# Two-layer transformer forward pass with sparse attention and product-key expert layers

A Trainium2 kernel in Tile, and a series of changes to it. Each change is traced through the code, then its result is given.

The kernel keeps the activations transposed in `self.xT` and runs two layers, each a token mixer followed by the `peer` expert layer, and then a final norm. Weights arrive by DMA through `feed`, whose `want` loads units into the ten `piece` slots ahead of use and, for units not listed as plain, cuts each into a high and a low F32R half that `mm3` multiplies as three products. In `peer`, a loop over 128 row units accumulates value products on TensorE into eight chunks held in four PSUM banks, while gathered tokens are handled beside it and the next layer's first units are cut near the end. Sums of squares for the next norm accumulate in `self.ss`, and `rms_rstd` turns them into `self.rstd` with one Newton step. Everything is written under `manual_schedule()`, while Tile supplies the semaphores and gives each tile a slot at its first write.

## The inputs

The reference program's inputs, by name, type and shape:

~~~text
x: float32 [1, 256, 1024]
c: float32 [1, 1024]
w_ada: float32 [2, 1024, 6144]
b_ada: float32 [2, 6144]
g_attn: float32 [2, 1024]
g_ffn: float32 [2, 1024]
w_in: float32 [2, 1024, 4888]
cmp_pe: float32 [2, 2, 32, 64]
cmp_w1: float32 [2, 2, 2048, 128]
cmp_w2: float32 [2, 2, 128, 64]
w_up_nsa: float32 [2, 512, 1024]
w_up_moba: float32 [2, 512, 1024]
w_out: float32 [2, 1024, 1024]
peer_wq: float32 [2, 1024, 2048]
peer_k1: float32 [2, 128, 128]
peer_k2: float32 [2, 128, 128]
peer_u: float32 [2, 16384, 1024]
peer_v: float32 [2, 16384, 1024]
g_final: float32 [1024]
~~~

## The kernel

This version passes the check below. Parts that the changes do not touch are left out, as marked.

~~~python
from itertools import chain
import numpy as np
import concourse.bacc as bacc
import concourse.bass as bass
import concourse.tile as tile
from concourse import mybir
from concourse.bass_utils import run_bass_kernel_spmd
F32 = mybir.dt.float32
F32R = mybir.dt.float32r
BF16 = mybir.dt.bfloat16
I32 = mybir.dt.int32
U32 = mybir.dt.uint32
AF = mybir.ActivationFunctionType
OP = mybir.AluOpType
AX = mybir.AxisListType
PSUM = bass.MemoryType.PSUM
D = 1024
SEQ = 256
DEPTH = 2
KC = 8
NT = 2
EPS = 1e-6
NEG = -1e30
SCALE = 0.125
NI = 128
PARTS = ((64, 2), (32, 4))
NG = sum(n for n, _ in PARTS)
ND = SEQ - NG
LOTS = NG
WIDE = 24576
NEXP = 128 * 128
W1 = 13
W2 = 8
UNIT = 1024
PIECES = 10
DEEP = 8
MD = 0
OD = 0
SD = (0, 1, 2)
QROW = 99
ROOMS = 14
AHEAD = QROW - (ROOMS * UNIT + ND - 1) // ND
F0 = 1
PAT = [(0, 2, 1), *[(1, 2, 1)] * 6]
FETCH_PACE = (0.8, 0.8)
SLACK = 1.5
BIAS = 1.2
T_Q = 2.7
T_U = 2.2
PLAN = "PDDD"
NOH = 4
ND_ = 3
NGB = 4
GE = 6
GP = 4
HAND = 9
CUTS = {NI - 6: 1, NI - 3: 2, NI - 2: 3}
V_PACE = (1.25, 8, 0.74)
BG = (1, 0.7)
N0 = 2
C01 = 0
C23 = 1
TH = 4
TL = 3
W4 = 4
CT = 2
SQ = 3
LATE = 0.3
U_W1 = 0
U_CMP = 4
U_KV = 8
U_NQ = 12
U_MQ = 16
U_MK = 20
U_MV = 24
U_GATE = 28
U_UP = 44
U_OUT = 52
U_WQ = 60
U_END = 76
C_ID, C_MASK, C_IOTA, C_COS, C_SIN, C_MC, C_M01, C_SELP, C_SELR, C_I50, C_STK, C_END = np.cumsum(
    [0, 128, 128, 128, 32, 32, 32, 32, 2, 8, 50, NG]).tolist()
V_C = 0
V_L = 8
V_LN = 48 + 8 + 8 + 32
V_GF = V_L + DEPTH * V_LN
V_END = V_GF + 8
S_W2K, S_W2V, S_K1, S_K2, S_NG, S_END = np.cumsum([0, 128, 64, 128, 128, 192]).tolist()
CAND_N = [16 // (a + 1) for a in range(8)]
CAND_OFF = np.cumsum([0] + CAND_N).tolist()
NCAND = CAND_OFF[-1] + 8
def ring_tiles():
    rooms = [*range(ROOMS), *[None] * DEEP]
    last, out = {}, {}
    for n in range(NI):
        while rooms and rooms[0] is not None and n > AHEAD + rooms[0] * UNIT // ND:
            rooms.pop(0)
        b = rooms.pop(0)
        rooms.append(b)
        if b is not None:
            out[n] = (b, last.get(b, -1))
            last[b] = n
    return out
class Build:
    def __init__(self, nc, tc, ctx, a, out):
        self.nc, self.tc, self.a, self.out = nc, tc, a, out
        pool = lambda name, bufs, **k: ctx.enter_context(tc.tile_pool(name=name, bufs=bufs, **k))
        self.cp = pool("const", 1)
        self.big = pool("big", 1)
        self.st = pool("stream", 1)
        self.wk = pool("work", 2)
        self.ps = pool("psum", 8, space=PSUM)
    def bank(self, dt=F32):
        return self.ps.tile([128, 512], dt, name="bank", tag="bank")
    def wide(self):
        return self.big.tile([128, WIDE], F32, name="wide", tag="wide", bufs=1)
    def side(self, dt):
        return self.big.tile([128, 8 * UNIT], dt, name="side", tag="side", bufs=1)
    def load_consts(self):
        nc, cp = self.nc, self.cp
        self.xT = cp.tile([128, KC, SEQ], F32, name="xT")
        self.vec = cp.tile([128, V_END], F32, name="vec")
        self.cst = cp.tile([128, C_END], F32, name="cst")
        self.mod = [cp.tile([128, 48], F32, name=f"mod{l}") for l in range(DEPTH)]
        self.small = [None] * DEPTH
        self.ones = cp.tile([128, 128], F32, name="ones")
        nc.gpsimd.memset(self.ones, 1.0)
        self.epst = cp.tile([128, 1], F32, name="epst")
        nc.gpsimd.memset(self.epst, EPS)
        self.epsd = cp.tile([1, 128], F32, name="epsd")
        nc.gpsimd.memset(self.epsd, EPS * D)
        self.bg = iter(())
        self.subs, self.put_off = [], False
        self.ss = None
        nc.sync.dma_start(self.vec, self.a["vec"])
        nc.sync.dma_start(self.cst, self.a["cst"])
        c = self.vec[:, V_C:V_C + 8]
        e = cp.tile([128, 8], F32, name="silu_e")
        nc.scalar.activation(e, c, AF.Exp, scale=-1.0)
        nc.vector.tensor_scalar(e, e, 1.0, None, op0=OP.add)
        nc.vector.reciprocal(e, e)
        self.sc = cp.tile([128, 8], F32, name="silu_c")
        nc.vector.tensor_mul(self.sc, c, e)
        self.load_sqrt()
        self.ident = self.cst[:, C_ID:C_ID + 128]
        self.iota = self.cst[:, C_IOTA:C_IOTA + 128]
        self.stack = self.cst[:, C_STK:C_STK + NG]
        nc.sync.dma_start(self.xT, self.a["xT"].rearrange("p (k t) -> p k t", k=KC))
        room = self.side(F32)
        self.begin = self.ada_steps(0, (1, 0), [room[:, i * UNIT:(i + 1) * UNIT] for i in range(8)], True)
        self.prepare(0)
        self.next[0](4, -1, most=0)
        next(self.begin)()
        self.S = self.layout_mixer(0)
        for s in self.silu_c():
            s()
        for k in range(KC):
            self.sum_sq(k)()
        for n in range(N0):
            next(self.begin)()
        self.rms_rstd()
        self.identb = cp.tile([128, 128], BF16, name="identb")
        nc.gpsimd.tensor_copy(self.identb, self.ident)
        self.iotab = cp.tile([1, 128], BF16, name="iotab")
        nc.gpsimd.tensor_copy(self.iotab, self.iota[0:1])
        w = 4 * ND_
        self.stepb = cp.tile([128, 128], BF16, name="stepb")
        nc.gpsimd.memset(self.stepb[:, :w], 0.0)
        nc.gpsimd.tensor_sub(self.stepb[:, w:], self.identb[:, w:], self.identb[:, :128 - w])
        self.onesb = cp.tile([1, 128], BF16, name="onesb")
        nc.gpsimd.memset(self.onesb, 1.0)
        self.maskb = cp.tile([128, 256], BF16, name="maskb")
        nc.gpsimd.memset(self.maskb[:, :128], 0.0)
        nc.gpsimd.tensor_copy(self.maskb[:, 128:], self.cst[:, C_MASK:C_MASK + 128])
    def first_norm(self):
        want = self.next[0]
        nc, m, v = self.nc, self.mod[0], self.vec[:, V_L:]
        def before(k, part):
            if part == 0:
                if k == C01:
                    want(0, 1, True, 0)
                if k == C23:
                    want(2, 1, True, 0)
                if 2 * k >= N0:
                    next(self.begin)()
            elif part == 1:
                if 2 * k + 1 >= N0:
                    next(self.begin)()
                nc.vector.tensor_scalar(gs[:, k:k + 1], m[:, 8 + k:9 + k], v[:, 8 + k:9 + k], 1.0, op0=OP.add, op1=OP.add)
                nc.vector.tensor_add(m[:, k:k + 1], m[:, k:k + 1], v[:, k:k + 1])
                nc.vector.tensor_mul(gs[:, k:k + 1], gs[:, k:k + 1], v[:, 48 + k:49 + k])
        gs = self.wk.tile([128, 8], F32, name="gs", tag="gs")
        self.norm_mod(0, 0, before, gs)
        self.load_small(0)
    def silu_c(self):
        nc = self.nc
        ds = {}
        def diag(h):
            ds[h] = []
            for j in range(4):
                if j % 2 == 0:
                    x = self.wk.tile([128, SEQ], F32, name="diag", tag="t2", bufs=3)
                ds[h].append(x[:, j % 2 * 128:j % 2 * 128 + 128])
                nc.vector.tensor_scalar(ds[h][j], self.ident, self.sc[:, 4 * h + j:4 * h + j + 1], None, op0=OP.mult)
        def spread(h):
            p = self.bank()
            for j in range(4):
                nc.tensor.matmul(p[:, j * 128:(j + 1) * 128], self.ones, ds[h][j], start=True, stop=True)
            nc.scalar.activation(self.S["silu"][:, h * 512:(h + 1) * 512], p, AF.Copy)
        for h in range(2):
            yield lambda h=h: diag(h)
            yield lambda h=h: spread(h)
    def load_sqrt(self):
        t = self.wk.tile([128, 1], F32, name="early", tag="early")
        self.nc.scalar.activation(t, self.epst, AF.Abs_reciprocal_sqrt)
    def ada_steps(self, l, parts, bufs, mixed=False):
        nc = self.nc
        todo = [s * 8 + j for s in parts for j in range(8)]
        if mixed:
            todo = [s * 8 + j for j in range(8) for s in parts]
        buf = lambda n: bufs[n % len(bufs)]
        def load(n):
            if n < len(todo):
                nc.sync.dma_start(buf(n), self.a["w_ada"][l, todo[n]])
        def step(n):
            u = todo[n]
            nc.vector.scalar_tensor_tensor(buf(n), buf(n), 1.0, self.S["silu"], op0=OP.mult, op1=OP.mult,
                                           accum_out=self.mod[l][:, u:u + 1])
            load(n + len(bufs))
            if u % 8 == 7 and not mixed:
                b = V_L + l * V_LN
                m = self.mod[l][:, u - 7:u + 1]
                nc.vector.tensor_add(m, m, self.vec[:, b + u - 7:b + u + 1])
        def first():
            for n in range(len(bufs)):
                load(n)
        yield first
        for n in range(len(todo)):
            yield lambda n=n: step(n)
    def tick(self):
        self.due += self.bg_pace
        if self.due >= 1:
            self.due -= 1
            s = next(self.bg, None)
            if s is not None:
                s()
    def sum_sq(self, k, lo=0, hi=SEQ, sq=None):
        if sq is None:
            sq = self.wk.tile([128, SEQ], F32, name="sq", tag="t2", bufs=3)[:, :hi - lo]
        self.nc.scalar.activation(sq, self.xT[:, k, lo:hi], AF.Square)
        return lambda: self.sum_chunk(sq, lo, hi, k)
    def sum_chunk(self, sq, lo, hi, k):
        if self.ss is None:
            self.ss = self.bank()
            self.nc.tensor.matmul(self.ss[:, :SEQ], self.epsd, self.ones[0:1, 0:1].to_broadcast([1, SEQ]), start=True,
                                  stop=False, skip_group_check=True)
        self.nc.tensor.matmul(self.ss[:, lo:hi], self.ones, sq, start=False, stop=k == KC - 1, skip_group_check=True)
    def busy(self, n):
        p = self.bank()
        for _ in range(n):
            self.nc.tensor.matmul(p, self.identb, self.maskb[:, None, :].to_broadcast([128, 2, 256]), start=True,
                                  stop=True)
    def rms_rstd(self, fill=0):
        nc = self.nc
        p, self.ss = self.ss[:, :SEQ], None
        r = self.rstd = self.wk.tile([128, SEQ], F32, name="rstd", tag="rstd", bufs=1)
        q = self.wk.tile([128, SEQ], F32, name="rms", tag="t2", bufs=3)
        nc.scalar.activation(r, p, AF.Abs_reciprocal_sqrt, scale=1.0 / D)
        nc.vector.tensor_mul(q, r, r)
        nc.vector.scalar_tensor_tensor(q, q, -0.5 / D, p, op0=OP.mult, op1=OP.mult)
        nc.vector.scalar_tensor_tensor(r, q, 1.5, r, op0=OP.add, op1=OP.mult)
        self.busy(fill)
    def norm_scale(self, l, which):
        g = self.vec[:, V_L + l * V_LN + 48 + 8 * which:][:, :8]
        self.gs = self.wk.tile([128, 8], F32, name="gs", tag="gs")
        self.nc.vector.scalar_tensor_tensor(self.gs, self.mod[l][:, 24 * which + 8:24 * which + 16], 1.0, g, op0=OP.add,
                                            op1=OP.mult)
    def norm_mod(self, l, which, before=None, gs=None):
        nc = self.nc
        m = self.mod[l][:, 24 * which:24 * which + 24]
        if not before:
            gs = self.gs
        hHL = [self.st.tile([128, KC // 2, 2, SEQ], F32R, name="hHL", tag="h", bufs=2) for _ in range(2)]
        self.h = [hHL[k // 4][:, k % 4] for k in range(KC)]
        if which:
            self.norm_whole(gs, m)
            return
        hs = {}
        by_pool = range(KC) if before else ()
        for k in range(KC + 1):
            if k < KC:
                if before and not k:
                    before(0, 0)
                    before(0, 1)
                if before and k + 1 < KC:
                    before(k + 1, 0)
                h = hs[k] = self.wk.tile([128, SEQ], F32, name="h", tag="t2", bufs=3)
                nc.vector.scalar_tensor_tensor(h, self.xT[:, k], gs[:, k:k + 1], self.rstd, op0=OP.mult, op1=OP.mult)
                if before and k + 1 < KC:
                    before(k + 1, 1)
                nc.scalar.activation(self.h[k][:, 0], h, AF.Identity, bias=m[:, k:k + 1])
                if k in by_pool:
                    nc.scalar.activation(h, h, AF.Identity, bias=m[:, k:k + 1])
                    nc.gpsimd.tensor_sub(self.h[k][:, 1], h, self.h[k][:, 0].bitcast(F32))
            if k and k - 1 not in by_pool:
                nc.vector.scalar_tensor_tensor(self.h[k - 1][:, 1], hs.pop(k - 1), m[:, k - 1:k],
                                               self.h[k - 1][:, 0].bitcast(F32), op0=OP.add, op1=OP.subtract)
    def norm_whole(self, gs, m):
        nc = self.nc
        self.whole = self.st.tile([128, KC, SEQ], F32, name="whole", tag="whole", bufs=1)
        for k in range(KC + 1):
            if k < KC:
                h = self.wk.tile([128, SEQ], F32, name="h", tag="t2", bufs=3)
                nc.vector.scalar_tensor_tensor(h, self.xT[:, k], gs[:, k:k + 1], self.rstd, op0=OP.mult, op1=OP.mult)
                nc.scalar.activation(self.h[k][:, 0], h, AF.Identity, bias=m[:, k:k + 1])
                nc.scalar.activation(self.whole[:, k], h, AF.Identity, bias=m[:, k:k + 1])
            if k:
                nc.vector.tensor_sub(self.h[k - 1][:, 1], self.whole[:, k - 1], self.h[k - 1][:, 0].bitcast(F32))
    def piece(self, dt):
        return self.st.tile([128, UNIT], dt, name="piece", tag="piece", bufs=PIECES)
    def raw(self):
        return self.piece(F32)
    def feed(self, srcs, early, plain=(), elsewhere=(), vec_share=lambda i: i % 2):
        nc = self.nc
        raws, Hs, Ls = early, {}, {}
        width = [x.shape[-1] for x in srcs]
        nxt = [0]
        loaded = set()
        def load(until, most):
            while nxt[0] < len(srcs) and (len(loaded) < most or nxt[0] <= until):
                i = nxt[0]
                nxt[0] += 1
                if i not in raws and i not in elsewhere:
                    raws[i] = self.raw()[:, :width[i]]
                    nc.sync.dma_start(raws[i], srcs[i])
                    loaded.add(i)
        def cut(i, pool):
            if i >= len(srcs) or i in Hs or i in plain:
                return
            Hs[i] = self.piece(F32R)[:, :width[i]]
            Ls[i] = self.piece(F32R)[:, :width[i]]
            nc.scalar.activation(Hs[i], raws[i], AF.Copy)
            eng = nc.gpsimd if pool or vec_share(i) else nc.vector
            self.subs.append(lambda: eng.tensor_sub(Ls[i], raws[i], Hs[i].bitcast(F32)))
            loaded.discard(i)
            if not self.put_off:
                self.flush()
        def want(i, ahead=2, pool=False, most=PIECES - 6):
            self.flush()
            loaded.difference_update([j for j in loaded if j < i])
            load(i + ahead, most)
            for j in range(i, i + ahead + 1):
                cut(j, pool)
                if j == i:
                    self.flush()
            return raws[i] if i in plain else (Hs.get(i), Ls.get(i))
        return want
    def flush(self):
        while self.subs:
            self.subs.pop(0)()
    def mm3(self, out, l, r, start, stop):
        mm = self.nc.tensor.matmul
        mm(out, l[0], r[0], start=start, stop=False, skip_group_check=True)
        mm(out, l[0], r[1], start=False, stop=False, skip_group_check=True)
        mm(out, l[1], r[0], start=False, stop=stop, skip_group_check=True)
    def proj_T(self, out, w, rhs=None, nk=KC, low_last=False):
        if low_last:
            for n, (a, b) in enumerate([(0, 0), (0, 1), (1, 0)]):
# ... lines 369 to 372 left out
        for k in range(nk):
            r = (self.h[k][:, 0], self.h[k][:, 1]) if rhs is None else [x[:, k] for x in rhs]
            self.mm3(out, [x[:, k] for x in w], r, k == 0, k == nk - 1)
    def proj_many(self, outs, ws):
        for k in range(KC):
            for out, w in zip(outs, ws):
                self.mm3(out, [x[:, k] for x in w], (self.h[k][:, 0], self.h[k][:, 1]), k == 0, k == KC - 1)
    def proj_tok(self, ps, w, i):
        for t in range(NT):
            for k in range(2):
                kk = i * 2 + k
                self.mm3(ps[t], [self.h[kk][:, c, t * 128:(t + 1) * 128] for c in range(2)],
                         [x[:, k * 512:(k + 1) * 512] for x in w], kk == 0, kk == KC - 1)
    def rope(self, src, t, n):
# ... lines 387 to 389 left out
        A, B = self.S["rope"]()
# ... lines 391 to 395 left out
    def flip4(self, src):
        p = self.bank()
        for j in range(4):
            self.nc.tensor.transpose(p[:, j * 128:(j + 1) * 128], src[:, j * 128:(j + 1) * 128], self.ident)
        return p.rearrange("p (j t) -> p j t", j=4)
    def put4(self, dst, p):
        nc = self.nc
        if len(dst.shape) == 4:
            nc.scalar.activation(dst[:64, 0], p[:64], AF.Copy)
            nc.vector.tensor_copy(dst[64:, 1], p[64:])
        else:
            nc.scalar.activation(dst, p, AF.Copy)
    def layout_mixer(self, l):
# ... lines 409 to 412 left out
        def take(sl, n):
            r = sl[:, off[0]:off[0] + n]
            off[0] += n
            return r
        def ring(views):
            n = [0]
            def nxt():
                n[0] += 1
                return views[n[0] % len(views)]
            return nxt
# ... lines 423 to 444 left out
        P = [take(sW, 1536) for _ in range(2)]
# ... lines 446 to 452 left out
    def softmax(self, sc, gates):
        nc, wk = self.nc, self.wk
        s0, s1 = sc
        mx = wk.tile([128, 2, 4], F32, name="mx", tag="mx")
        sm = wk.tile([128, 2, 4], F32, name="sm", tag="sm")
# ... lines 458 to 463 left out
        P = self.S["P"]()
# ... lines 465 to 491 left out
    def flip_probs(self, P):
        nc = self.nc
        ps = []
        for i in range(2):
            p = self.bank()
            for jj in range(2):
                for t in range(2):
                    nc.tensor.transpose(p[:, jj * 256 + t * 128:jj * 256 + t * 128 + 128],
                                        P[:, 2 * i + jj, t * 128:(t + 1) * 128], self.ident)
            ps.append(p.rearrange("p (j q) -> p j q", j=2))
        p = self.bank()
        for j in range(4):
            nc.tensor.transpose(p[:, j * 128:(j + 1) * 128], P[:, j, 256:], self.ident)
        ps.append(p.rearrange("p (j q) -> p j q", j=4))
        return ps
    def put_probs(self, ps):
        nc, PT = self.nc, self.S["PT"]
        nc.scalar.activation(PT[:, 0:2, :256], ps[0], AF.Copy)
        nc.vector.tensor_copy(PT[:, 2:4, :256], ps[1])
        nc.scalar.activation(PT[:, :, 256:], ps[2], AF.Copy)
    def values(self, hbs, tail=None):
        mm = lambda o, l, r, st, sp: self.nc.tensor.matmul(o, l, r, start=st, stop=sp, skip_group_check=True)
        PT = self.S["PT"]
        for j, (q, k, V, o, first) in enumerate(hbs):
            mm(o, V[0], PT[:, j, :256], first, False)
            mm(o[:, 128:], V[1], PT[:, j, 256:], False, tail is None and j == 3)
        if tail:
            mm(tail[0], tail[1], tail[2], False, True)
    def o_split(self, oH, oL, p):
        nc = self.nc
        nc.scalar.activation(oH, p, AF.Copy)
        nc.vector.tensor_sub(oL, p, oH.bitcast(F32))
    def layer_stream(self, l):
        W = self.a["W"][l]
        units = [*range(U_CMP, U_KV), "ng", *range(U_KV, U_MQ), *range(U_W1, U_CMP), *range(U_MQ, U_END)]
        srcs = [self.a["small"][l, :, S_NG:S_NG + 192] if u == "ng" else W[u] for u in units]
        pos = {u: i for i, u in enumerate(units)}
        pos["u"] = len(units)
        early = {}
        srcs += [self.a["uT"][l, i] for i in range(NI)]
        return self.feed(srcs, early, [*[pos[u] for u in range(U_W1, U_CMP)], *range(pos["u"], len(srcs))],
                         [pos["u"] + n for n in ring_tiles()], lambda i: i > pos[U_WQ] + 2 and self.on_pool(i)), pos, early, srcs
    def token_mixer(self, l, want, pos):
        nc, wk = self.nc, self.wk
        S = self.S
        z = self.side(F32R)
        S["o"] = z[:, :4096].rearrange("p (c j t) -> p c j t", c=2, j=8)
        S["y"] = z[:, 4096:8192].rearrange("p (c j t) -> p c j t", c=2, j=8)
        sm = self.small[l]
        chunk = lambda u: [x.rearrange("p (k n) -> p k n", k=KC) for x in want(pos[u])]
        late = []
        box = {}
        def defer(n, f):
            late.append([n, f])
        def slot(f=None, tick=True):
            if f is not None:
                f()
            if tick:
                self.tick()
            for x in late:
                x[0] -= 1
            while True:
                due = next((x for x in late if x[0] < 0), None)
                if due is None:
                    break
# ... lines 557 to 562 left out
        def blocks(kv, g, p):
            blk = p[:, :SEQ].rearrange("p (c m r) -> p c m r", c=16, m=8)
            for par in range(2):
                rows = slice(par * 64, par * 64 + 64)
                for mh in range(2):
                    nc.vector.tensor_tensor(
                        out=S["B"][rows, kv, mh * 8:mh * 8 + 8, g, 0:15],
                        in0=blk[rows, mh:mh + 15, :, par].rearrange("p c m -> p m c"),
                        in1=pe[rows, kv * 16 + mh * 8:kv * 16 + mh * 8 + 8][:, :, None].to_broadcast([64, 8, 15]),
                        op=OP.add)
        def cmp_units():
            ws = [[x.rearrange("p (k n) -> p k n", k=KC) for x in want(i, 3 - i, most=0)] for i in range(4)]
            want(3, 1, most=0)
            ps = [self.bank() for _ in range(4)]
            self.proj_many([p[:, :SEQ] for p in ps], ws)
            for i in range(4):
                defer(1, lambda i=i: blocks(i // 2, i % 2, ps[i]))
        def hid_unit(i):
            w1 = want(pos[U_W1 + i])
            if i == 0:
                box["hid"] = self.bank()
            ph, kv = box["hid"], i // 2
            for m in range(8):
                mm = 8 * (i % 2) + m
                nc.tensor.matmul(ph[:, kv * 32:kv * 32 + 32], w1[:, m * 128:(m + 1) * 128],
                                 S["B"][:, kv, mm].rearrange("p g c -> p (g c)"), start=(mm == 0), stop=(mm == 15))
        def hid_act():
            nc.scalar.activation(S["hid"].rearrange("p a g c -> p (a g c)"), box["hid"][:, :64], AF.Gelu_apprx_tanh)
            nc.vector.tensor_copy(S["VE"], S["hid"][:, 1][:, :, None, :].to_broadcast([128, 2, 4, 16]))
        def hid_out():
            p = box["kv"] = self.bank()
            nc.tensor.matmul(p[:, 0:32], sm[:, S_W2K:S_W2K + 128], S["hid"][:, 0].rearrange("p g c -> p (g c)"),
                             start=True, stop=True)
            nc.tensor.matmul(p[:, 64:128], S["VE"].rearrange("p g j c -> p (g j c)"), sm[:, S_W2V:S_W2V + 64],
                             start=True, stop=True)
        def hid_put():
            p = box["kv"]
            kp = p[:, 0:32].rearrange("p (g c) -> p g c", g=2)
            for e in range(2):
                nc.vector.tensor_scalar(S["KBD"][:, :, e, :], kp, selp[:, e:e + 1], None, op0=OP.mult)
            nc.vector.tensor_tensor(out=S["VBD"], in0=p[:, 64:128][:, None, :].to_broadcast([128, 8, 64]),
                                    in1=selr[:, :, None].to_broadcast([128, 8, 64]), op=OP.mult)
        def cmp_scores():
            p = box["cs"] = self.bank()
            for t in range(NT):
                for pr in range(4):
                    o = t * 128 + pr * 32
                    nc.tensor.matmul(p[:, o:o + 32], S["nqT"][:, pr, t * 128:(t + 1) * 128],
                                     S["KBD"][:, pr // 2].rearrange("p e c -> p (e c)"), start=True, stop=True)
        sc = S["csc"]
        mc = self.cst[:, C_MC:C_MC + 32].rearrange("p (t c) -> p t c", t=NT)
        m01 = self.cst[:, C_M01:C_M01 + 32].rearrange("p (t c) -> p t c", t=NT)
        cmx = wk.tile([128, NT, 8], F32, name="cmx", tag="cmx", bufs=1)
# ... lines 616 to 633 left out
        def cmp_flip():
            p = box["cf"] = self.bank()
            for t in range(NT):
                nc.tensor.transpose(p[:, t * 128:(t + 1) * 128], sc[:, t].rearrange("p h c -> p (h c)"), self.ident)
        def ng_unit():
# ... lines 639 to 641 left out
            def act():
                nc.scalar.activation(S["nge"][:24], p[:24, :SEQ], AF.Exp, scale=-1.0)
            def flip():
                p2 = box["ngp"] = self.bank()
                for t in range(NT):
                    nc.tensor.transpose(p2[:, t * 24:t * 24 + 24], S["nge"][:24, t * 128:(t + 1) * 128],
                                        self.ident[:24, :24])
            def put():
                g = wk.tile([128, 48], F32, name="gates", tag="gates", bufs=1)
                nc.vector.tensor_scalar(g, box["ngp"][:, :48], 1.0, None, op0=OP.add)
                nc.vector.reciprocal(g, g)
                S["gates"] = g.rearrange("p (t h b) -> p t h b", t=NT, h=8)
# ... lines 654 to 668 left out
            def flip():
                for dst, src in jobs:
                    out.append((dst, self.flip4(src)))
            def put():
                for dst, p in out:
                    self.put4(dst, p)
            defer(0, flip)
            defer(1, put)
        def keys(ps):
            jobs = []
            for t in range(NT):
                kd = S["qk"]().rearrange("p (h e d) -> p h e d", h=4, e=2)
                src = ps[t][:, :256].rearrange("p (h d) -> p h d", h=4)
                A, B = self.rope(src, t, 4)
# ... lines 683 to 688 left out
        def heads(raw_dst, rot_dst):
            def done(ps):
                jobs = []
                for t in range(NT):
                    src = ps[t].rearrange("p (h d) -> p h d", h=8)
                    x = S["qk"]().rearrange("p (h d) -> p h d", h=8)
                    A, B = self.rope(src, t, 8)
# ... lines 696 to 705 left out
        def plain_values(ps):
            for t in range(NT):
                nc.scalar.activation(S["vM"][:, t], ps[t], AF.Copy)
        def gate_unit(j):
            w = chunk(U_GATE + j)
            p = self.bank()
            self.proj_T(p[:, :SEQ], w)
            defer(1, lambda: nc.scalar.activation(S["gate"][:, j], p[:, :SEQ], AF.Tanh, scale=0.5))
# ... lines 714 to 722 left out
        def filler(n=1):
            for _ in range(n):
                slot(fill.pop(0) if fill else None)
# ... lines 726 to 773 left out
            def exps():
                st["P"] = next(st["steps"])
            def maxima():
                st["steps"] = self.softmax(st.pop("s"), groups[n][1]())
                next(st["steps"])
# ... lines 779 to 781 left out
        def middle(n):
            ps = self.flip_probs(state[n]["P"])
            defer(MD, lambda: self.put_probs(ps))
        def end(n):
            hbs, tail, outs = groups[n][0]()
            self.values(hbs, tail)
            def put():
                for j, p in outs:
                    self.o_split(S["o"][:, 0, j], S["o"][:, 1, j], p)
            defer(OD, put)
# ... lines 792 to 805 left out
        ga = wk.tile([128, 8], F32, name="ga", tag="ga")
# ... lines 807 to 831 left out
        def out_unit(j):
            w = chunk(U_OUT + j)
            p = self.bank()
            self.proj_T(p[:, :SEQ], w, [yy[:, 0], yy[:, 1]])
            out_put(j, p)
        def out_put(j, p):
            def add():
                nc.vector.scalar_tensor_tensor(self.xT[:, j], p[:, :SEQ], ga[:, j:j + 1], self.xT[:, j],
                                               op0=OP.mult, op1=OP.add)
                f = self.sum_sq(j)
                defer(0 if j == KC - 1 else 1, f)
            defer(0 if j == KC - 1 else 1, add)
# ... lines 844 to 856 left out
    def dve(self, us):
        self.tv = max(self.tv, self.now) + us
        return self.tv
    def pool(self, us):
        self.tp = max(self.tp, self.tv if us > 1.5 else 0.0, self.now) + us
        return self.tp
    def on_pool(self, i):
        a, b = max(self.tp, self.now) + 2.3, max(self.tv, self.now) + 1.14
        if a <= b + BIAS:
            self.tp = a
        else:
            self.tv = b
        return a <= b + BIAS
    def topk_steps(self, l, qT, Q, t, halves):
        nc, wk = self.nc, self.wk
        off = [0]
        def take(n):
            r = Q[:, off[0]:off[0] + n]
            off[0] += n
            return r
# ... lines 877 to 904 left out
        def scores(n):
# ... lines 906 to 911 left out
            return p
        def build(tab, dst, a0, hs):
            for a in range(a0, a0 + 4):
                n = CAND_N[a]
# ... lines 916 to 920 left out
        def index_tab(hs):
            for s in range(2):
                nc.vector.tensor_copy(idf[:, s, hs], idx[:, s, hs])
            nc.vector.tensor_scalar(idf[:, 0, hs], idf[:, 0, hs], 128.0, None, op0=OP.mult)
# ... lines 925 to 933 left out
        def pick(h):
            nc.vector.tensor_reduce(expt[:, h], ohs[h % 2], axis=AX.X, op=OP.add)
        g = srt[:, 256:].rearrange("p (h k) -> p h k", h=8)
        def gate_softmax():
            nc.vector.tensor_tensor(out=g, in0=top, in1=top[:, :, 0:1].to_broadcast([128, 8, 16]), op=OP.subtract)
            nc.scalar.activation(g, g, AF.Exp)
        def gate_norm():
            s = wk.tile([128, 8], F32, name="gsum", tag="gsum")
            nc.vector.tensor_reduce(s, g, axis=AX.X, op=OP.add)
            nc.vector.reciprocal(s, s)
            nc.vector.tensor_tensor(out=g, in0=g, in1=s[:, :, None].to_broadcast([128, 8, 16]), op=OP.mult)
# ... lines 945 to 976 left out
        def turn_rows(hs):
            p = ps[hs.start + 1] = self.bank()
            spread(expt, p, hs)
            done["r", hs.start] = self.now + 0.8
# ... lines 981 to 992 left out
        def level1(n, s):
            h = 2 * n
            top16([(val[:, s, h + e], idx[:, s, h + e], box[n][:, (2 * s + e) * 128:(2 * s + e + 1) * 128])
                   for e in range(2)], 128)
            if s == 0:
                ask(n + 1)
        def ask(n):
            if n < 4 and n not in box and self.q_done >= 4 * n + 4:
                box[n] = scores(n)
                done["s", n] = self.now + 1.5
                self.asked[t] = n == 3
        def mark(key, f):
            f()
            done[key] = self.dve(0.0)
        INF = 1e9
# ... lines 1008 to 1059 left out
        def join(a):
            n, per = PARTS[a]
            h2 = junk.rearrange("p (k s t) -> p k s t", k=KC, s=per)
            for k in range(KC):
                nc.vector.tensor_copy(h2[:, k], self.whole[:, k, None, starts[a]:starts[a] + n].to_broadcast([128, per, n]))
        def tokens(a, half):
            p = self.bank()
            for j in range(4):
                k = 4 * half + j
                nc.tensor.transpose(p[:, j * 128:(j + 1) * 128], junk[:, k * 128:(k + 1) * 128], self.ident)
            nc.scalar.activation(htok[a][:, half * 512:half * 512 + 512], p, AF.Copy)
        def dot(n, lot, a):
            nc.vector.scalar_tensor_tensor(junk, box[n], 1.0, htok[a], op0=OP.mult, op1=OP.mult,
                                           accum_out=dots[:, lot:lot + 1])
        def weigh():
            nc.scalar.activation(dots, dots, AF.Gelu_apprx_tanh)
            self.weighed = 1
        def gated():
            nc.vector.tensor_mul(dots, dots, self.ggate)
            self.weighed = 2
        begun = set()
        def axpy(n, lot, a):
            if a not in begun:
                begun.add(a)
                nc.vector.tensor_scalar(acc[a], box[n], dots[:, lot:lot + 1], None, op0=OP.mult)
            else:
                nc.vector.scalar_tensor_tensor(acc[a], box[n], dots[:, lot:lot + 1], acc[a], op0=OP.mult, op1=OP.add)
# ... lines 1087 to 1094 left out
        def step(n):
            pump()
            todo[n][2](n, todo[n][1], todo[n][4])
            free.append(box[n])
# ... lines 1099 to 1109 left out
    def peer(self, l, want, pos, early, then):
        nc, wk = self.nc, self.wk
        G, flat = self.side(F32), self.wide()
        A = flat[:, :NI * ND].rearrange("p (i t) -> p i t", i=NI)
        Q = flat[:, QROW * ND:NI * ND]
        qT = flat[:, NI * ND:NI * ND + 4096].rearrange("p (j t) -> p j t", j=16)
        tab = wk.tile([128, 2 * ND + 128 + 3 * LOTS], F32, name="routes", tag="routes", bufs=1)
# ... lines 1117 to 1129 left out
        END = (0.0, None, None)
        def head(x):
            if x not in heads:
                heads[x] = next(x, None)
            return heads[x]
        def route(force=False):
            for r in routes:
                s = head(r)
# ... lines 1138 to 1148 left out
        def finish():
            while route(True):
                pass
            assert all(self.routed)
        def gather():
            s = head(gathers)
            if s is None or not s[0]():
                return False
            del heads[gathers]
            self.dve(1.2)
            s[1]()
            return True
        def fill(pace, most):
            if self.rows:
                credit[0] = min(credit[0] + pace, 3.0)
# ... lines 1164 to 1196 left out
        more = [self.st.tile([128, 2, UNIT], F32, name="rows", tag="h", bufs=2) for _ in range(2)]
# ... lines 1198 to 1202 left out
        def differences(tb):
# ... lines 1204 to 1210 left out
            nc.tensor.matmul(v, self.low[:, t // 128], sel.to_broadcast([128, 4, 128]), start=False, stop=True,
                             skip_group_check=True)
        def begin(tb):
            if tb >= nb:
                return
            o2 = ohs[tb % NOH][:, 4:8].rearrange("p a n -> p (a n)")
            nc.scalar.activation(o2, diffs[tb % ND_], AF.Abs)
# ... lines 1218 to 1228 left out
        def spread_gates(tb):
            o1, o2 = oh.pop(0)
            p = gates[tb % NGB].rearrange("p (i t) -> p i t", t=4)
            for j in range(4):
                nc.tensor.matmul(p[:, :, j], o2[:, j], o1[:, j], start=True, stop=True, skip_group_check=True)
            return p
# ... lines 1235 to 1271 left out
        seen = wk.tile([128, 1], F32, name="seen", tag="seen", bufs=1)
# ... lines 1273 to 1275 left out
        for tb in range(nb):
            n = tb + NOH - 2
            if n < nb:
                oh.append(one_hots(n))
            if n + 2 < nb:
                differences(n + 2)
            if tb == 2:
                want(0, -1, most=PIECES - NOH)
                for n in range(4):
                    i = PIECES - NOH + n
                    ahead[i] = flat[:, NI * ND + n * UNIT:NI * ND + (n + 1) * UNIT]
                    nc.sync.dma_start(ahead[i], vsrc[i])
                for n in range(2):
# ... lines 1289 to 1291 left out
                self.pump()
            p = spread_gates(tb) if tb else first
            w = A[:, :, tb * 4:tb * 4 + 4]
            nc.vector.tensor_tensor(out=w, in0=w, in1=p, op=OP.mult)
        banks = [self.bank() for _ in range(4)]
        acc = [banks[k // 2][:, (k % 2) * SEQ:(k % 2) * SEQ + ND] for k in range(KC)]
        gate = self.mod[l][:, 40:48]
        squares = G[:, :KC * NG].rearrange("p (k t) -> p k t", k=KC)
        def add(k, lo, hi, x):
            nc.vector.scalar_tensor_tensor(self.xT[:, k, lo:hi], x, gate[:, k:k + 1], self.xT[:, k, lo:hi], op0=OP.mult,
                                           op1=OP.add)
        def gathered_part():
            at, col = SEQ, 0
            for a, (n, _) in enumerate(PARTS):
                p = self.bank()
                at -= n
                for k in range(KC):
                    nc.tensor.matmul(p[:, k * n:(k + 1) * n], self.gacc[a][:, k * 128:(k + 1) * 128],
                                     self.stack[:, col:col + n], start=True, stop=True, skip_group_check=True)
                for k in range(KC):
                    add(k, at, at + n, p[:, k * n:(k + 1) * n])
                col += n
            nc.scalar.activation(squares, self.xT[:, :, ND:], AF.Square)
        for i in range(NI):
            if i == NI - HAND:
                then([*[flat[:, NI * ND + n * UNIT:][:, :UNIT] for n in range(4)],
                      *[spare[:, n * UNIT:(n + 1) * UNIT] for n in range(2)]])
            if l + 1 < DEPTH and i in CUTS:
                self.next[0](0, CUTS[i], most=0)
            r = want(i, most=DEEP if i < NI - 8 else 4)
            for k in range(KC):
                nc.tensor.matmul(acc[k], r[:, k * 128:(k + 1) * 128], dst(i), start=i == 0 and k % 2 == 0, stop=i == NI - 1,
                                 skip_group_check=True)
            credit[0] = min(credit[0] + V_PACE[0 if i < V_PACE[1] else 2], 2.0)
            if credit[0] > 0 and head(gathers) is not None and V_PACE[1] <= i < NI - 9:
                nc.vector.tensor_copy(seen, ahead[max(ahead)][:, 0:1])
            while credit[0] > 0 and gather():
                credit[0] -= 1
            if i == NI - GE:
                while gather():
                    pass
            if i == NI - GP:
                gathered_part()
            if i == NI - 2:
                for k in range(KC):
                    self.sum_chunk(squares[:, k], ND, SEQ, k)
            if i == NI - SQ:
                self.load_sqrt()
        sums = []
        for k in range(KC):
            add(k, 0, ND, acc[k])
            sums.append(self.sum_sq(k, 0, ND, G[:, UNIT + k * ND:UNIT + (k + 1) * ND]))
            if k:
                sums.pop(0)()
        while sums:
            sums.pop(0)()
        if l + 1 < DEPTH:
            self.S = self.layout_mixer(l + 1)
        if l + 1 < DEPTH:
            self.norm_scale(l + 1, 0)
        self.rms_rstd(W2)
    def final(self):
        nc = self.nc
        y = self.side(F32)[:, :2048].rearrange("p (k t) -> p k t", k=KC)
        for k in range(KC):
            nc.vector.scalar_tensor_tensor(y[:, k], self.xT[:, k], self.vec[:, V_GF + k:V_GF + k + 1], self.rstd,
                                           op0=OP.mult, op1=OP.mult)
            if k % 2:
                nc.sync.dma_start(self.out[:, (k - 1) * SEQ:(k + 1) * SEQ], y[:, k - 1:k + 1].rearrange("p k t -> p (k t)"))
    def run(self):
        with self.tc.manual_schedule():
            self.load_consts()
            for l in range(DEPTH):
                self.layer(l)
            self.final()
    def prepare(self, l, rooms=()):
        if l == DEPTH:
            return
        self.small[l] = self.wk.tile([128, S_NG], F32, name="small", tag="small", bufs=1)
        self.tv = self.tp = self.now = 0.0
        self.next = self.layer_stream(l)
        for n, r in enumerate(rooms):
            self.next[2][n] = r[:, :self.next[3][n].shape[-1]]
            self.nc.sync.dma_start(self.next[2][n], self.next[3][n])
        if l:
            self.load_small(l)
    def load_small(self, l):
        self.nc.sync.dma_start(self.small[l], self.a["small"][l, :, :S_NG])
    def layer(self, l):
        want, pos, early, _ = self.next
        self.due, self.bg_pace = 0.0, BG[l]
        ada = self.S["ada"]
# ... lines 1384 to 1454 left out
def kernel(x, c, w_ada, b_ada, g_attn, g_ffn, w_in, cmp_pe, cmp_w1, cmp_w2, w_up_nsa, w_up_moba, w_out, peer_wq,
# ... lines 1456 to 1460 left out
    aps = {k: nc.dram_tensor(f"in_{k}_dram", v.shape, mybir.dt.from_np(v.dtype), kind="ExternalInput").ap()
           for k, v in arrs.items()}
    out = nc.dram_tensor("out_0_dram", (128, KC * SEQ), F32, kind="ExternalOutput").ap()
# ... lines 1464 to 1469 left out
~~~

## The check

Each version is built for the chip and then run in the instruction-level simulator with its race detector on. The run must end, and the outputs must be finite and agree with the reference within bounds. A version can fail by a data race (a PSUM bank conflict among them), a semaphore race, a deadlock, NaN or inf, wrong values, a read of memory that it has not written, or a refusal by the build. The simulator fills memory that was never written with NaN and refuses most reads of bytes that still belong to an earlier tile. Tile gives a tile its slot at its first write; tiles of one tag take their slots in the order in which the code first writes them, while other ready work may be reordered; a deadlock over slots is found when the kernel is built.

## Change 1, to the kernel above

~~~diff
--- before.py
+++ after.py
@@ -52,7 +52,8 @@
 ND_ = 3
 NGB = 4
 GE = 6
-GP = 4
+TAIL = 4
+GP = (1, 4)
 HAND = 9
 CUTS = {NI - 6: 1, NI - 3: 2, NI - 2: 3}
 V_PACE = (1.25, 8, 0.74)
@@ -127,8 +128,6 @@
         nc.gpsimd.memset(self.ones, 1.0)
         self.epst = cp.tile([128, 1], F32, name="epst")
         nc.gpsimd.memset(self.epst, EPS)
-        self.epsd = cp.tile([1, 128], F32, name="epsd")
-        nc.gpsimd.memset(self.epsd, EPS * D)
         self.bg = iter(())
         self.subs, self.put_off = [], False
         self.ss = None
@@ -251,10 +250,10 @@
         return lambda: self.sum_chunk(sq, lo, hi, k)
     def sum_chunk(self, sq, lo, hi, k):
         if self.ss is None:
-            self.ss = self.bank()
-            self.nc.tensor.matmul(self.ss[:, :SEQ], self.epsd, self.ones[0:1, 0:1].to_broadcast([1, SEQ]), start=True,
-                                  stop=False, skip_group_check=True)
-        self.nc.tensor.matmul(self.ss[:, lo:hi], self.ones, sq, start=False, stop=k == KC - 1, skip_group_check=True)
+            self.ss, start = self.bank(), True
+        else:
+            start = False
+        self.nc.tensor.matmul(self.ss[:, lo:hi], self.ones, sq, start=start, stop=k == KC - 1, skip_group_check=True)
     def busy(self, n):
         p = self.bank()
         for _ in range(n):
@@ -265,11 +264,12 @@
         p, self.ss = self.ss[:, :SEQ], None
         r = self.rstd = self.wk.tile([128, SEQ], F32, name="rstd", tag="rstd", bufs=1)
         q = self.wk.tile([128, SEQ], F32, name="rms", tag="t2", bufs=3)
-        nc.scalar.activation(r, p, AF.Abs_reciprocal_sqrt, scale=1.0 / D)
-        nc.vector.tensor_mul(q, r, r)
-        nc.vector.scalar_tensor_tensor(q, q, -0.5 / D, p, op0=OP.mult, op1=OP.mult)
+        nc.scalar.activation(r, p, AF.Abs_reciprocal_sqrt, bias=self.epst, scale=1.0 / D)
+        nc.vector.scalar_tensor_tensor(q, r, -0.5 / D, r, op0=OP.mult, op1=OP.mult)
+        nc.vector.scalar_tensor_tensor(q, p, EPS * D, q, op0=OP.add, op1=OP.mult)
         nc.vector.scalar_tensor_tensor(r, q, 1.5, r, op0=OP.add, op1=OP.mult)
-        self.busy(fill)
+        if fill:
+            self.busy(fill)
     def norm_scale(self, l, which):
         g = self.vec[:, V_L + l * V_LN + 48 + 8 * which:][:, :8]
         self.gs = self.wk.tile([128, 8], F32, name="gs", tag="gs")
@@ -1312,6 +1312,10 @@
                     add(k, at, at + n, p[:, k * n:(k + 1) * n])
                 col += n
             nc.scalar.activation(squares, self.xT[:, :, ND:], AF.Square)
+        def product(k, i, r):
+            nc.tensor.matmul(acc[k], r[:, k * 128:(k + 1) * 128], dst(i), start=i == 0 and k % 2 == 0, stop=i == NI - 1,
+                             skip_group_check=True)
+        tail = []
         for i in range(NI):
             if i == NI - HAND:
                 then([*[flat[:, NI * ND + n * UNIT:][:, :UNIT] for n in range(4)],
@@ -1319,9 +1323,9 @@
             if l + 1 < DEPTH and i in CUTS:
                 self.next[0](0, CUTS[i], most=0)
             r = want(i, most=DEEP if i < NI - 8 else 4)
-            for k in range(KC):
-                nc.tensor.matmul(acc[k], r[:, k * 128:(k + 1) * 128], dst(i), start=i == 0 and k % 2 == 0, stop=i == NI - 1,
-                                 skip_group_check=True)
+            tail.append((i, r))
+            for k in range(KC if i < NI - TAIL else 0):
+                product(k, *tail.pop() if k == KC - 1 else tail[-1])
             credit[0] = min(credit[0] + V_PACE[0 if i < V_PACE[1] else 2], 2.0)
             if credit[0] > 0 and head(gathers) is not None and V_PACE[1] <= i < NI - 9:
                 nc.vector.tensor_copy(seen, ahead[max(ahead)][:, 0:1])
@@ -1330,19 +1334,21 @@
             if i == NI - GE:
                 while gather():
                     pass
-            if i == NI - GP:
-                gathered_part()
-            if i == NI - 2:
-                for k in range(KC):
-                    self.sum_chunk(squares[:, k], ND, SEQ, k)
             if i == NI - SQ:
                 self.load_sqrt()
         sums = []
         for k in range(KC):
+            for i, r in tail:
+                product(k, i, r)
             add(k, 0, ND, acc[k])
             sums.append(self.sum_sq(k, 0, ND, G[:, UNIT + k * ND:UNIT + (k + 1) * ND]))
             if k:
                 sums.pop(0)()
+            if k == GP[0]:
+                gathered_part()
+            if k == GP[1]:
+                for j in range(KC):
+                    self.sum_chunk(squares[:, j], ND, SEQ, j)
         while sums:
             sums.pop(0)()
         if l + 1 < DEPTH:
~~~

The change defers the value products of the last four row units to a per-chunk loop after the row loop, moves `gathered_part` and its sums there, and moves epsilon from `sum_chunk` into `rms_rstd`. Two things are to be checked: whether the `piece` slots suffice for the units held in `tail` beside the next layer's cuts, and whether one `start=True` in `sum_chunk` serves both column ranges of `self.ss`.

`CUTS` cuts next-layer units 0 and 1 at i = 122, unit 2 at 125 and unit 3 at 126. Each `cut` writes two `piece` tiles; the raws lie in rooms handed to `then`. `want` loads row unit 127 at i = 124, and `TAIL = 4` leaves units 124 to 127 in `tail`. When unit 3 is cut, six cut tiles and four row units hold all ten slots.

`Hs[3]` therefore waits on ScalarE for unit 124, whose last reader is `product(7, 124, r)`. Ahead of it on TensorE stands `sum_chunk` for chunk 0, popped at k = 1. That matmul reads the square which `sum_sq` queues on ScalarE behind `Hs[3]`. Under `manual_schedule()` ScalarE and TensorE each keep their instructions in program order, so the circle closes. The next `wide` waits too, because unit 3's room lies in `flat`.

In `sum_chunk`, the first matmul covers columns 0:160 on all 128 partitions. By the Trainium skill's page "PSUM — Partial Sum Buffer" it clears the whole bank's written bits, so columns 160:256 would start by overwriting. That place holds; the slots do not.

Verdict: it deadlocks.

Result: the version deadlocked.

~~~text
DeadlockException: Deadlock detected!
Tile wide_7890 (needed by I-7891, InstMemset from kernel.py::432) is waiting for a slot of tag 'wide' (without tag= or offset=, a tile's tag is its name) of pool 'big' (bufs=1); all of that tag's slots are held by wide_2692.
Tile piece_7786 (needed by I-7788, InstActivation from kernel.py::342) is waiting for a slot of tag 'piece' (without tag= or offset=, a tile's tag is its name) of pool 'stream' (bufs=10); all of that tag's slots are held by piece_7694, piece_7706, piece_7724, piece_7753, piece_7754, piece_7757, piece_7758, piece_7778, piece_7780, piece_7781.
If the tiles on a line above must be live at the same time, raise bufs= for their tag or give some of them another tag.
  line 1470, in kernel: with tile.TileContext(nc) as tc, ExitStack() as ctx:
~~~

## Change 2, to the kernel above

~~~diff
--- before.py
+++ after.py
@@ -52,7 +52,8 @@
 ND_ = 3
 NGB = 4
 GE = 6
-GP = 4
+TAIL = 2
+GP = (1, 4)
 HAND = 9
 CUTS = {NI - 6: 1, NI - 3: 2, NI - 2: 3}
 V_PACE = (1.25, 8, 0.74)
@@ -127,8 +128,6 @@
         nc.gpsimd.memset(self.ones, 1.0)
         self.epst = cp.tile([128, 1], F32, name="epst")
         nc.gpsimd.memset(self.epst, EPS)
-        self.epsd = cp.tile([1, 128], F32, name="epsd")
-        nc.gpsimd.memset(self.epsd, EPS * D)
         self.bg = iter(())
         self.subs, self.put_off = [], False
         self.ss = None
@@ -251,10 +250,10 @@
         return lambda: self.sum_chunk(sq, lo, hi, k)
     def sum_chunk(self, sq, lo, hi, k):
         if self.ss is None:
-            self.ss = self.bank()
-            self.nc.tensor.matmul(self.ss[:, :SEQ], self.epsd, self.ones[0:1, 0:1].to_broadcast([1, SEQ]), start=True,
-                                  stop=False, skip_group_check=True)
-        self.nc.tensor.matmul(self.ss[:, lo:hi], self.ones, sq, start=False, stop=k == KC - 1, skip_group_check=True)
+            self.ss, start = self.bank(), True
+        else:
+            start = False
+        self.nc.tensor.matmul(self.ss[:, lo:hi], self.ones, sq, start=start, stop=k == KC - 1, skip_group_check=True)
     def busy(self, n):
         p = self.bank()
         for _ in range(n):
@@ -265,11 +264,12 @@
         p, self.ss = self.ss[:, :SEQ], None
         r = self.rstd = self.wk.tile([128, SEQ], F32, name="rstd", tag="rstd", bufs=1)
         q = self.wk.tile([128, SEQ], F32, name="rms", tag="t2", bufs=3)
-        nc.scalar.activation(r, p, AF.Abs_reciprocal_sqrt, scale=1.0 / D)
-        nc.vector.tensor_mul(q, r, r)
-        nc.vector.scalar_tensor_tensor(q, q, -0.5 / D, p, op0=OP.mult, op1=OP.mult)
+        nc.scalar.activation(r, p, AF.Abs_reciprocal_sqrt, bias=self.epst, scale=1.0 / D)
+        nc.vector.scalar_tensor_tensor(q, r, -0.5 / D, r, op0=OP.mult, op1=OP.mult)
+        nc.vector.scalar_tensor_tensor(q, p, EPS * D, q, op0=OP.add, op1=OP.mult)
         nc.vector.scalar_tensor_tensor(r, q, 1.5, r, op0=OP.add, op1=OP.mult)
-        self.busy(fill)
+        if fill:
+            self.busy(fill)
     def norm_scale(self, l, which):
         g = self.vec[:, V_L + l * V_LN + 48 + 8 * which:][:, :8]
         self.gs = self.wk.tile([128, 8], F32, name="gs", tag="gs")
@@ -1312,6 +1312,10 @@
                     add(k, at, at + n, p[:, k * n:(k + 1) * n])
                 col += n
             nc.scalar.activation(squares, self.xT[:, :, ND:], AF.Square)
+        def product(k, i, r):
+            nc.tensor.matmul(acc[k], r[:, k * 128:(k + 1) * 128], dst(i), start=i == 0 and k % 2 == 0, stop=i == NI - 1,
+                             skip_group_check=True)
+        tail = []
         for i in range(NI):
             if i == NI - HAND:
                 then([*[flat[:, NI * ND + n * UNIT:][:, :UNIT] for n in range(4)],
@@ -1330,19 +1334,21 @@
             if i == NI - GE:
                 while gather():
                     pass
-            if i == NI - GP:
-                gathered_part()
-            if i == NI - 2:
-                for k in range(KC):
-                    self.sum_chunk(squares[:, k], ND, SEQ, k)
             if i == NI - SQ:
                 self.load_sqrt()
         sums = []
         for k in range(KC):
+            for i, r in tail:
+                product(k, i, r)
             add(k, 0, ND, acc[k])
             sums.append(self.sum_sq(k, 0, ND, G[:, UNIT + k * ND:UNIT + (k + 1) * ND]))
             if k:
                 sums.pop(0)()
+            if k == GP[0]:
+                gathered_part()
+            if k == GP[1]:
+                for j in range(KC):
+                    self.sum_chunk(squares[:, j], ND, SEQ, j)
         while sums:
             sums.pop(0)()
         if l + 1 < DEPTH:
~~~

The change moves epsilon from `sum_chunk` into `rms_rstd`, moves `gathered_part` and its sums into the closing chunk loop, and adds `product` and a `tail` list while keeping the old product loop. Two things are to be checked: whether every product reaches `acc[k]` exactly once with `tail` as filled, and whether the first `sum_chunk`'s `start=True` leaves the other columns of `self.ss` to be overwritten, then accumulated.

The row loop keeps its own `nc.tensor.matmul(acc[k], ...)` for i = 0 to 127 and k = 0 to 7, which is 1024 products, with `start` at i = 0 on even k and `stop` at i = 127. Its body never touches `tail`, so `for i, r in tail:` makes no trip and `product` is not called. Every product is issued once, ahead of `add(k, 0, ND, acc[k])`.

At k = 1 the popped `sum_chunk` opens `self.ss` over columns 0:160 with `start=True`. `self.ones` gives 128 output partitions, and the Trainium skill's page "PSUM — Partial Sum Buffer" states that such a matmul clears the bits of the whole bank in the quadrants it writes. At k = 4 the sums over 160:256 follow: j = 0 overwrites and j = 1 to 7 add.

`gathered_part` fills `squares` at k = 1, in columns 0:768 of `G`, apart from the others at 1024:2304. Banks come to 4 + 1 + 2 = 7 of 8. `bias=self.epst` and `EPS * D` in `rms_rstd` supply the term that the seed added.

Verdict: it passes the check.

Result: the version passed the check.

## Change 3, on top of change 2

~~~diff
--- before.py
+++ after.py
@@ -1323,9 +1323,9 @@
             if l + 1 < DEPTH and i in CUTS:
                 self.next[0](0, CUTS[i], most=0)
             r = want(i, most=DEEP if i < NI - 8 else 4)
-            for k in range(KC):
-                nc.tensor.matmul(acc[k], r[:, k * 128:(k + 1) * 128], dst(i), start=i == 0 and k % 2 == 0, stop=i == NI - 1,
-                                 skip_group_check=True)
+            tail.append((i, r))
+            for k in range(KC if i < NI - TAIL else 0):
+                product(k, *tail.pop() if k == KC - 1 else tail[-1])
             credit[0] = min(credit[0] + V_PACE[0 if i < V_PACE[1] else 2], 2.0)
             if credit[0] > 0 and head(gathers) is not None and V_PACE[1] <= i < NI - 9:
                 nc.vector.tensor_copy(seen, ahead[max(ahead)][:, 0:1])
~~~

The change appends each row unit to `tail`, issues products through `product` at once for all but the last `TAIL` units, and leaves those to the closing chunk loop. Two things are to be checked: whether the `piece` slots hold the deferred units together with the next layer's cuts without a circular wait, and whether the `tail.pop()` and `tail[-1]` expression gives each unit all its `KC` products exactly once.

`CUTS` writes four `piece` tiles at i = 122, two at 125 and two at 126, with the raws in rooms handed to `then`. `want` loads row unit 127 at i = 124, when only three units are counted against `most` = 4. Once unit 124 is multiplied, four cut tiles and units 125 to 127 hold 7 of 10 slots; unit 2's cut makes 9. Unit 125 is below `NI - TAIL` = 126, so its eight products are issued in its own trip. At i = 126 `Hs[3]` takes the tenth slot and `Ls[3]` the one that unit 125 returns. Those products stand earlier on TensorE and need neither tile. Eight cut tiles and units 126 and 127 then fill ten exactly, and the closing squares on ScalarE queue behind a cut that already has its slot.

The star applies to the whole conditional: `tail[-1]` serves k = 0 to 6, and `tail.pop()` serves k = 7 and empties the list. That gives 126 × 8 products. Units 126 and 127 stay, and the closing loop adds 2 × 8, in order, before each `add`, which totals 1024.

Verdict: it passes the check.

Result: the version passed the check.

## Change 4, to the kernel above

~~~diff
--- before.py
+++ after.py
@@ -173,24 +173,34 @@
         nc.gpsimd.memset(self.maskb[:, :128], 0.0)
         nc.gpsimd.tensor_copy(self.maskb[:, 128:], self.cst[:, C_MASK:C_MASK + 128])
     def first_norm(self):
-        want = self.next[0]
         nc, m, v = self.nc, self.mod[0], self.vec[:, V_L:]
-        def before(k, part):
-            if part == 0:
-                if k == C01:
-                    want(0, 1, True, 0)
-                if k == C23:
-                    want(2, 1, True, 0)
-                if 2 * k >= N0:
-                    next(self.begin)()
-            elif part == 1:
-                if 2 * k + 1 >= N0:
-                    next(self.begin)()
-                nc.vector.tensor_scalar(gs[:, k:k + 1], m[:, 8 + k:9 + k], v[:, 8 + k:9 + k], 1.0, op0=OP.add, op1=OP.add)
-                nc.vector.tensor_add(m[:, k:k + 1], m[:, k:k + 1], v[:, k:k + 1])
-                nc.vector.tensor_mul(gs[:, k:k + 1], gs[:, k:k + 1], v[:, 48 + k:49 + k])
         gs = self.wk.tile([128, 8], F32, name="gs", tag="gs")
-        self.norm_mod(0, 0, before, gs)
+        b1 = self.wk.tile([128, 8], F32, name="b1", tag="gs")
+        nc.gpsimd.tensor_scalar(b1, v[:, 8:16], 1.0, None, op0=OP.add)
+        hHL = [self.st.tile([128, KC // 2, 2, SEQ], F32R, name="hHL", tag="h", bufs=2) for _ in range(2)]
+        self.h = [hHL[k // 4][:, k % 4] for k in range(KC)]
+        self.whole = self.st.tile([128, KC, SEQ], F32, name="whole", tag="whole", bufs=1)
+        def steps(until):
+            while self.begun < until:
+                next(self.begin)()
+                self.begun += 1
+        def scale(k):
+            nc.vector.scalar_tensor_tensor(gs[:, k:k + 1], m[:, 8 + k:9 + k], b1[:, k:k + 1], v[:, 48 + k:49 + k],
+                                           op0=OP.add, op1=OP.mult)
+            nc.scalar.activation(m[:, k:k + 1], m[:, k:k + 1], AF.Identity, bias=v[:, k:k + 1])
+        self.begun = N0
+        steps(2)
+        scale(0)
+        for k in range(KC):
+            steps(min(2 * k + 3, 2 * KC))
+            h = self.wk.tile([128, SEQ], F32, name="h", tag="t2", bufs=3)
+            nc.vector.scalar_tensor_tensor(h, self.xT[:, k], gs[:, k:k + 1], self.rstd, op0=OP.mult, op1=OP.mult)
+            nc.scalar.activation(self.whole[:, k], h, AF.Identity, bias=m[:, k:k + 1])
+            nc.scalar.activation(self.h[k][:, 0], self.whole[:, k], AF.Copy)
+            nc.gpsimd.tensor_sub(self.h[k][:, 1], self.whole[:, k], self.h[k][:, 0].bitcast(F32))
+            if k + 1 < KC:
+                steps(2 * k + 4)
+                scale(k + 1)
         self.load_small(0)
     def silu_c(self):
         nc = self.nc
~~~

The change rewrites `first_norm` to run its own ada steps and scaling, build `self.whole` and split it into `self.h`, and drops its early `want` calls. Two things are to be checked: whether every `scale(k)` follows the ada steps that write `m[:, k]` and `m[:, 8 + k]`, and whether `cmp_units` can still cut its four units within the `piece` slots without those calls.

With `mixed`, `todo` runs 8, 0, 9, 1 up to 15, 7, so step 2k writes `m[:, 8 + k]` and step 2k + 1 writes `m[:, k]`. `load_consts` draws the loader and `N0` = 2 steps, and `self.begun` starts at 2, so `scale(0)` finds columns 8 and 0 written. Each `scale(k + 1)` follows `steps(2 * k + 4)`, which has drawn steps 0 to 2k + 3, its own pair included. At k = 6 the count reaches 16, the last step, and `min` stops it there. `gs` and `b1` take the two slots of tag `gs`.

`load_consts` has loaded raws 0 to 3 through `(4, -1, most=0)`, which takes four `piece` slots. `want(0, 3, most=0)` in `cmp_units` adds eight cut tiles. With subtractions issued at once, `Hs[3]` and `Ls[3]` reuse the slots of raws 0 and 1, whose readers stand earlier. With `put_off`, three raws, four `Hs` and `Ls[0]` make 8. Unit 4 then brings the count to 8 + 2 = 10, and `Ls[4]` waits for the matmuls of `proj_many`, which do not wait for it.

Verdict: it passes the check.

Result: the version passed the check.

## Change 5, on top of change 4

~~~diff
--- before.py
+++ after.py
@@ -57,9 +57,8 @@
 CUTS = {NI - 6: 1, NI - 3: 2, NI - 2: 3}
 V_PACE = (1.25, 8, 0.74)
 BG = (1, 0.7)
-N0 = 2
-C01 = 0
-C23 = 1
+N0 = 3
+HEAD = 4
 TH = 4
 TL = 3
 W4 = 4
@@ -127,8 +126,6 @@
         nc.gpsimd.memset(self.ones, 1.0)
         self.epst = cp.tile([128, 1], F32, name="epst")
         nc.gpsimd.memset(self.epst, EPS)
-        self.epsd = cp.tile([1, 128], F32, name="epsd")
-        nc.gpsimd.memset(self.epsd, EPS * D)
         self.bg = iter(())
         self.subs, self.put_off = [], False
         self.ss = None
@@ -241,10 +238,13 @@
                 b = V_L + l * V_LN
                 m = self.mod[l][:, u - 7:u + 1]
                 nc.vector.tensor_add(m, m, self.vec[:, b + u - 7:b + u + 1])
-        def first():
-            for n in range(len(bufs)):
+        def first(a, b):
+            for n in range(a, b):
                 load(n)
-        yield first
+        head = HEAD if mixed else 0
+        if mixed:
+            yield lambda: first(0, head)
+        yield lambda: first(head, len(bufs))
         for n in range(len(todo)):
             yield lambda n=n: step(n)
     def tick(self):
@@ -261,10 +261,10 @@
         return lambda: self.sum_chunk(sq, lo, hi, k)
     def sum_chunk(self, sq, lo, hi, k):
         if self.ss is None:
-            self.ss = self.bank()
-            self.nc.tensor.matmul(self.ss[:, :SEQ], self.epsd, self.ones[0:1, 0:1].to_broadcast([1, SEQ]), start=True,
-                                  stop=False, skip_group_check=True)
-        self.nc.tensor.matmul(self.ss[:, lo:hi], self.ones, sq, start=False, stop=k == KC - 1, skip_group_check=True)
+            self.ss, start = self.bank(), True
+        else:
+            start = False
+        self.nc.tensor.matmul(self.ss[:, lo:hi], self.ones, sq, start=start, stop=k == KC - 1, skip_group_check=True)
     def busy(self, n):
         p = self.bank()
         for _ in range(n):
@@ -275,44 +275,33 @@
         p, self.ss = self.ss[:, :SEQ], None
         r = self.rstd = self.wk.tile([128, SEQ], F32, name="rstd", tag="rstd", bufs=1)
         q = self.wk.tile([128, SEQ], F32, name="rms", tag="t2", bufs=3)
-        nc.scalar.activation(r, p, AF.Abs_reciprocal_sqrt, scale=1.0 / D)
-        nc.vector.tensor_mul(q, r, r)
-        nc.vector.scalar_tensor_tensor(q, q, -0.5 / D, p, op0=OP.mult, op1=OP.mult)
+        nc.scalar.activation(r, p, AF.Abs_reciprocal_sqrt, bias=self.epst, scale=1.0 / D)
+        nc.vector.scalar_tensor_tensor(q, r, -0.5 / D, r, op0=OP.mult, op1=OP.mult)
+        nc.vector.scalar_tensor_tensor(q, p, EPS * D, q, op0=OP.add, op1=OP.mult)
         nc.vector.scalar_tensor_tensor(r, q, 1.5, r, op0=OP.add, op1=OP.mult)
-        self.busy(fill)
+        if fill:
+            self.busy(fill)
     def norm_scale(self, l, which):
         g = self.vec[:, V_L + l * V_LN + 48 + 8 * which:][:, :8]
         self.gs = self.wk.tile([128, 8], F32, name="gs", tag="gs")
         self.nc.vector.scalar_tensor_tensor(self.gs, self.mod[l][:, 24 * which + 8:24 * which + 16], 1.0, g, op0=OP.add,
                                             op1=OP.mult)
-    def norm_mod(self, l, which, before=None, gs=None):
+    def norm_mod(self, l, which):
         nc = self.nc
         m = self.mod[l][:, 24 * which:24 * which + 24]
-        if not before:
-            gs = self.gs
+        gs = self.gs
         hHL = [self.st.tile([128, KC // 2, 2, SEQ], F32R, name="hHL", tag="h", bufs=2) for _ in range(2)]
         self.h = [hHL[k // 4][:, k % 4] for k in range(KC)]
         if which:
             self.norm_whole(gs, m)
             return
         hs = {}
-        by_pool = range(KC) if before else ()
         for k in range(KC + 1):
             if k < KC:
-                if before and not k:
-                    before(0, 0)
-                    before(0, 1)
-                if before and k + 1 < KC:
-                    before(k + 1, 0)
                 h = hs[k] = self.wk.tile([128, SEQ], F32, name="h", tag="t2", bufs=3)
                 nc.vector.scalar_tensor_tensor(h, self.xT[:, k], gs[:, k:k + 1], self.rstd, op0=OP.mult, op1=OP.mult)
-                if before and k + 1 < KC:
-                    before(k + 1, 1)
                 nc.scalar.activation(self.h[k][:, 0], h, AF.Identity, bias=m[:, k:k + 1])
-                if k in by_pool:
-                    nc.scalar.activation(h, h, AF.Identity, bias=m[:, k:k + 1])
-                    nc.gpsimd.tensor_sub(self.h[k][:, 1], h, self.h[k][:, 0].bitcast(F32))
-            if k and k - 1 not in by_pool:
+            if k:
                 nc.vector.scalar_tensor_tensor(self.h[k - 1][:, 1], hs.pop(k - 1), m[:, k - 1:k],
                                                self.h[k - 1][:, 0].bitcast(F32), op0=OP.add, op1=OP.subtract)
     def norm_whole(self, gs, m):
@@ -539,7 +528,8 @@
         pos["u"] = len(units)
         early = {}
         srcs += [self.a["uT"][l, i] for i in range(NI)]
-        return self.feed(srcs, early, [*[pos[u] for u in range(U_W1, U_CMP)], *range(pos["u"], len(srcs))],
+        whole = [] if l else range(pos[U_CMP], pos[U_CMP] + 4)
+        return self.feed(srcs, early, [*whole, *[pos[u] for u in range(U_W1, U_CMP)], *range(pos["u"], len(srcs))],
                          [pos["u"] + n for n in ring_tiles()], lambda i: i > pos[U_WQ] + 2 and self.on_pool(i)), pos, early, srcs
     def token_mixer(self, l, want, pos):
         nc, wk = self.nc, self.wk
@@ -581,10 +571,17 @@
                         in1=pe[rows, kv * 16 + mh * 8:kv * 16 + mh * 8 + 8][:, :, None].to_broadcast([64, 8, 15]),
                         op=OP.add)
         def cmp_units():
-            ws = [[x.rearrange("p (k n) -> p k n", k=KC) for x in want(i, 3 - i, most=0)] for i in range(4)]
-            want(3, 1, most=0)
             ps = [self.bank() for _ in range(4)]
-            self.proj_many([p[:, :SEQ] for p in ps], ws)
+            if l:
+                ws = [[x.rearrange("p (k n) -> p k n", k=KC) for x in want(i, 3 - i, most=0)] for i in range(4)]
+                want(3, 1, most=0)
+                self.proj_many([p[:, :SEQ] for p in ps], ws)
+            else:
+                ws = [want(i, 3 - i, most=0).rearrange("p (k n) -> p k n", k=KC) for i in range(4)]
+                want(3, 2, most=2)
+                for k in range(KC):
+                    for p, w in zip(ps, ws):
+                        nc.tensor.matmul(p[:, :SEQ], w[:, k], self.whole[:, k], start=k == 0, stop=k == KC - 1)
             for i in range(4):
                 defer(1, lambda i=i: blocks(i // 2, i % 2, ps[i]))
         def hid_unit(i):
~~~

The change splits the first ada loads in two, sets `N0` to 3, moves epsilon into `rms_rstd`, and computes layer 0's `cmp_units` from uncut weights and `self.whole`. Two things are to be checked: whether `self.begun` matches the ada steps actually drawn from `self.begin`, so that each `scale(k)` reads written columns of `m`, and whether `want` returns and keeps the four plain `piece` tiles until their matmuls.

With `mixed`, `ada_steps` now yields two loaders, `first(0, head)` and `first(head, len(bufs))`, before its 16 steps. `load_consts` draws one by `next(self.begin)()` and then `N0` = 3 more: the second loader, step 0 and step 1. `todo` begins 8, 0, 9, 1, so columns 8 and 0 of `self.mod[0]` are written. `first_norm` sets `self.begun = N0`, a count of 3 with two steps drawn.

`scale(0)` reads columns 8 and 0 and is served. At k = 0, `steps(3)` draws nothing and `steps(4)` draws only step 2, which writes column 9. `scale(1)` reads column 9, and then its ScalarE activation reads `m[:, 1:2]`. Step 3 writes that column, and it is drawn only at k = 1, after this read. The read falls on bytes of `self.mod[0]` not yet written; step 3 would then also overwrite the column after `v` was added to it.

Units 0 to 3 are plain, so `cut` returns early and `want` hands back `raws[i]`. `want(3, 2, most=2)` adds two raws and four cut tiles, and 4 + 2 + 4 fills the ten slots, so that place holds.

Verdict: it reads memory that it has not written, or goes out of bounds.

Result: the version read memory that it had not written, or went out of bounds.

~~~text
RuntimeError: Attempt to read data for sbuf tensor mod0_75 (id: 9) accessed memory that's uninitialized
~~~
